# A change to a kernel

A Trainium2 kernel in Tile. Each change is traced through the code before it is run; then its result is given, and at the end why.

## The inputs

From the reference program:

~~~python
D_MODEL = 1024
BATCH = 1
SEQ = 1024
DEPTH = 1
CHUNK = 64
Q_BLOCK = 128
SB_HEADS = 8
SB_HEAD_DIM = 64
SB_WIDTH = SB_HEADS * SB_HEAD_DIM
GLA_HEADS = 4
GLA_KEY_WIDTH = D_MODEL // 2
GLA_VALUE_WIDTH = D_MODEL
GLA_DK = GLA_KEY_WIDTH // GLA_HEADS
GLA_DV = GLA_VALUE_WIDTH // GLA_HEADS
GLA_GATE_RANK = 16
GLA_GATE_TAU = 16.0
D_FF = 4 * D_MODEL
EPS = 1e-6
SPLIT_SIZES = (SB_WIDTH, SB_WIDTH, SB_WIDTH,
               GLA_KEY_WIDTH, GLA_KEY_WIDTH, GLA_VALUE_WIDTH, GLA_VALUE_WIDTH, GLA_GATE_RANK,
               D_MODEL, D_MODEL)
D_IN = 3 * SB_WIDTH + 2 * GLA_KEY_WIDTH + 2 * GLA_VALUE_WIDTH + GLA_GATE_RANK + 2 * D_MODEL
kernel_name = 'hybrid_stickbreak_gla_sqrelu_block'
_drawn_inputs = setup_inputs
def setup_inputs(seed: int = 0) -> dict:
    key = jax.random.key(seed)
    ks = jax.random.split(key, 16)
    f32 = jnp.float32
    def w(k, shape, fan_in):
        return jax.random.normal(k, shape, f32) * (fan_in ** -0.5)
    def gain(k, shape):
        return 1.0 + 0.02 * jax.random.normal(k, shape, f32)
    return {
        'x': jax.random.normal(ks[0], (BATCH, SEQ, D_MODEL), f32),
        'norm_mix': gain(ks[1], (DEPTH, D_MODEL)),
        'w_in': w(ks[2], (DEPTH, D_MODEL, D_IN), D_MODEL),
        'w_gate_up': w(ks[3], (DEPTH, GLA_GATE_RANK, GLA_KEY_WIDTH), GLA_GATE_RANK),
        'b_gate_up': 0.1 * jax.random.normal(ks[4], (DEPTH, GLA_KEY_WIDTH), f32),
        'gla_norm': gain(ks[5], (DEPTH, GLA_DV)),
        'w_proj_sb': w(ks[6], (DEPTH, SB_WIDTH, D_MODEL), SB_WIDTH),
        'w_proj_gla': w(ks[7], (DEPTH, GLA_VALUE_WIDTH, D_MODEL), GLA_VALUE_WIDTH),
        'w_out': w(ks[8], (DEPTH, D_MODEL, D_MODEL), D_MODEL),
        'norm_mlp': gain(ks[9], (DEPTH, D_MODEL)),
        'w_ff1': w(ks[10], (DEPTH, D_MODEL, D_FF), D_MODEL),
        'w_ff2': w(ks[11], (DEPTH, D_FF, D_MODEL), D_FF),
        'norm_final': gain(ks[12], (D_MODEL,)),
    }
def setup_inputs(seed=0):
    import zlib
    import numpy as np
    out = dict(_drawn_inputs(seed))
    spreads = {}
    factors = {'norm_mix': 3.29,
     'b_gate_up': 3.939,
     'gla_norm': 8.0,
     'norm_mlp': 10.855,
     'norm_final': 8.254}
    for name, (base, spread) in spreads.items():
        noise = np.random.default_rng([zlib.crc32(name.encode()), seed]).standard_normal(out[name].shape)
        drawn = base * np.exp(spread * noise) if base else spread * noise
        out[name] = __import__('jax').numpy.asarray(drawn.astype(out[name].dtype))
    for name, factor in factors.items():
        out[name] = (out[name] * factor).astype(out[name].dtype)
    return out
~~~

## The kernel

This version passes the check below. Parts that the changes do not touch are left out, as marked.

~~~python
from contextlib import ExitStack
import concourse.bass as bass
import concourse.tile as tile
from concourse import mybir
from concourse.masks import make_identity
from concourse._compat import with_exitstack
F32 = mybir.dt.float32
F32R = mybir.dt.float32r
I32 = mybir.dt.int32
AF = mybir.ActivationFunctionType
ALU = mybir.AluOpType
PSUM = bass.MemoryType.PSUM
DRAM = bass.MemoryType.DRAM
P = 128
T = 1024
D = 1024
NT = T // P
KT = D // P
HALF = 512
FF = 4096
NF = FF // P
EPS = 1e-6
SB_PAIRS = 4
SB_D = 64
G_HEADS = 4
DV = 256
RANK = 16
TAU = 16.0
LEVELS = (64, 32, 16, 8, 4, 2)
GLA_FILL = (1, 1, 0, 1, 1, 0, 1, 3)
VG_AHEAD = 1
VG_START = 2
MASK_AFTER = 4
WG_AFTER = 2
SB_GATES = (3, 2, 3)
SB_FILL = ((0, 1, 3, 2, 1, 2, 0, 1), (0, 1, 3, 1, 1, 1, 1, 1), (0, 1, 2, 2, 1, 2, 1, 1), (0, 2, 2, 2, 3, 1, 1, 1))
SBQ, SBK, SBV = 0, 512, 1024
GQ, GK, GV, GO, GL = 1536, 2048, 2560, 3584, 4608
GATE_A, GATE_B = 4624, 5648
@with_exitstack
def hybrid_block_kernel(ctx, tc, x, norm_mix, w_in, w_gate_up, b_gate_up, gla_norm, w_proj_sb, w_proj_gla,
                        w_out, norm_mlp, w_ff1, w_ff2, norm_final, out):
    nc = tc.nc
    x, out = x[0], out[0]
    w_in, w_gate_up, w_proj_sb, w_proj_gla = w_in[0], w_gate_up[0], w_proj_sb[0], w_proj_gla[0]
    w_out, w_ff1, w_ff2 = w_out[0], w_ff1[0], w_ff2[0]
    const = ctx.enter_context(tc.tile_pool(name="const", bufs=1))
    wp = ctx.enter_context(tc.tile_pool(name="wp", bufs=2))
    dram = ctx.enter_context(tc.tile_pool(name="dram", bufs=1, space=DRAM))
    small = ctx.enter_context(tc.tile_pool(name="small", bufs=4))
    nc.scalar.preload_act_table_set("natural_log_exp_and_others")
    ident = const.tile([P, P], F32, name="ident")
    make_identity(nc, ident)
    mhalf = const.tile([P, 1], F32, name="mhalf")
    nc.vector.memset(mhalf, -0.5)
    one = const.tile([P, 1], F32, name="one")
    nc.vector.memset(one, 1.0)
    mix_b = dram.tile([KT, P, T], F32, name="mix_b")
    gate_a = dram.tile([KT, P, T], F32, name="gate_a")
    gate_b = dram.tile([KT, P, T], F32, name="gate_b")
    o_gla = dram.tile([KT, P, T], F32, name="o_gla")
    x2_d = [dram.tile([P, D], F32, name=f"x2_d{tt}") for tt in range(NT)]
    def split_sb(hi, lo, src, hi_eng, lo_eng=nc.vector):
        if hi_eng is nc.scalar:
            nc.scalar.copy(out=hi, in_=src)
        else:
            hi_eng.tensor_copy(out=hi, in_=src)
        lo_eng.tensor_tensor(out=lo, in0=src, in1=hi.bitcast(F32), op=ALU.subtract)
    def load_w(shape, pieces, pool=None, tag="w", lo_eng=nc.vector, bufs=2):
        pool = pool or wp
        raw = wp.tile(shape, F32, tag="raw", name="raw", bufs=2)
        for dst, src in pieces(raw):
            nc.sync.dma_start(out=dst, in_=src)
        hi = pool.tile(shape, F32R, tag=tag + "hi", name="whi", bufs=bufs)
        lo = pool.tile(shape, F32R, tag=tag + "lo", name="wlo", bufs=bufs)
        split_sb(hi, lo, raw, nc.scalar, lo_eng)
        return hi, lo
    def load_cols(w, c0, nk=KT):
        return load_w([P, nk, P], lambda r: [(r, w[:, c0:c0 + P].rearrange("(k p) c -> p k c", p=P))])
    def load_nat(w, c0, pool=None, tag="w", lo_eng=nc.vector):
        return [load_w([P, 4, DV], lambda r: [(r, w[kh * 512:(kh + 1) * 512, c0:c0 + DV].rearrange("(k p) c -> p k c", p=P))],
                       pool=pool, tag=tag, lo_eng=lo_eng)
                for kh in range(2)]
    rstd_ins = []
    def rstd_of(ss, n):
        ms = small.tile([P, 1], F32, tag="ms", name="ms")
        if n == 1:
            nc.vector.tensor_scalar(out=ms, in0=ss, scalar1=EPS, scalar2=None, op0=ALU.add)
        else:
            nc.vector.scalar_tensor_tensor(out=ms, in0=ss[:, 0:1], scalar=EPS, in1=ss[:, 1:2], op0=ALU.add, op1=ALU.add)
        r = small.tile([P, 1], F32, tag="rstd", name="rstd")
        rstd_ins.append(nc.gpsimd.tensor_tensor(out=r, in0=ms, in1=mhalf, op=ALU.pow).ins)
        return r
    def square_sum(out, in_, ss, n):
        return nc.scalar.activation(out=out, in_=in_, func=AF.Square, scale=float(n) ** -0.5, accum_out=ss).ins
    def mm3(ps, sh, sl, mh, ml, first, last):
        nc.tensor.matmul(ps, lhsT=sh, rhs=mh, start=first, stop=False)
        nc.tensor.matmul(ps, lhsT=sh, rhs=ml, start=False, stop=False)
        nc.tensor.matmul(ps, lhsT=sl, rhs=mh, start=False, stop=last)
    big = ctx.enter_context(tc.tile_pool(name="big", bufs=1))
    def big_tiles(shape, name):
        return [tuple(big.tile(shape, F32R, tag=f"big_{t}{i}", name=f"{name}_{t}{i}") for t in ("hi", "lo")) for i in range(2)]
    ht = big_tiles([P, KT, HALF], "ht")
    ps_fill = ctx.enter_context(tc.tile_pool(name="ps_fill", bufs=2, space=PSUM))
    ps_stack = ExitStack()
    ps = ps_stack.enter_context(tc.tile_pool(name="ps", bufs=1, space=PSUM))
    def bank(shape, tag, bufs=1, name="bank"):
        return ps.tile(shape, F32, tag=tag, name=name, bufs=bufs)
    def transpose_hl(src, dst, tags, bufs=1):
        for kg in range(2):
            pt = (ps_fill if tags[kg] == "fill" else ps).tile([P, 4, P], F32, tag=tags[kg], name="pt", bufs=bufs)
            for j in range(4):
                nc.tensor.transpose(pt[:, j, :], src[kg][:, j * P:(j + 1) * P], ident)
            hi, lo = dst(kg)
            nc.scalar.copy(out=hi, in_=pt)
            nc.vector.tensor_tensor(out=lo, in0=pt, in1=hi.bitcast(F32), op=ALU.subtract)
    def proj_t(w, half):
        whi, wlo = w
        acc = ps_fill.tile([P, HALF], F32, tag="fill", name="mmt")
        hh, hl = ht[half]
        for k in range(KT):
            mm3(acc, whi[:, k, :], wlo[:, k, :], hh[:, k, :], hl[:, k, :], k == 0, k == KT - 1)
        return acc
    def proj_n(w, tt, n, ring="mm"):
        if ring == "fill":
            acc = ps_fill.tile([P, n], F32, tag="fill", name="mmn")
        else:
            acc = bank([P, n], "mm", 2, "mmn")
        sl = slice(tt % 4 * P, (tt % 4 + 1) * P)
        hh, hl = ht[tt // 4]
        per = KT // len(w)
        for k in range(KT):
            whi, wlo = w[k // per]
            mm3(acc, hh[:, k, sl], hl[:, k, sl], whi[:, k % per, :], wlo[:, k % per, :], k == 0, k == KT - 1)
        return acc
    stage = ctx.enter_context(tc.tile_pool(name="stage", bufs=2))
    fillers = []
    def fill(n=1):
        for _ in range(min(n, len(fillers))):
            fillers.pop(0)()
    def queue_unit(load, halves):
        w = []
        def half_unit(i):
            if not w:
                w.append(load())
            halves(w[0], i)
        for i in range(2):
            fillers.append(lambda i=i: half_unit(i))
    def queue_gate(c0, dst):
        def halves(w, half):
            acc = proj_t(w, half)
            raw = stage.tile([P, HALF], F32, tag="gate", name="gate", bufs=2)
            nc.scalar.copy(out=raw, in_=acc)
            nc.sync.dma_start(out=dst[:, half * HALF:(half + 1) * HALF], in_=raw)
        queue_unit(lambda: load_cols(w_in, c0), halves)
    gates = [(GATE_B + ct * P, gate_b[ct]) for ct in range(KT)] + [(GATE_A + ct * P, gate_a[ct]) for ct in range(KT)]
    gla_stack = ExitStack()
    gc = gla_stack.enter_context(tc.tile_pool(name="gc", bufs=1))
    gw = gla_stack.enter_context(tc.tile_pool(name="gw", bufs=1))
    NLEV = 7
    glow = gc.tile([96, T], F32R, name="glow")
    nc.gpsimd.memset(glow.bitcast(F32), 0.0)
    g_mix = []
    x_tiles = []
    norm_ins = dict(act=[], dve=[])
    def load_x(tt):
        halves = []
        for j in range(2):
            xt = gw.tile([P, HALF], F32, tag="lev", name="xt", bufs=NLEV)
            nc.sync.dma_start(out=xt, in_=x[tt * P:(tt + 1) * P, j * HALF:(j + 1) * HALF])
            halves.append(xt)
        x_tiles.append(halves)
    def norm_in(tt):
        halves = x_tiles[tt]
        ss = small.tile([P, 2], F32, tag="ss2", name="ss2")
        for j in range(2):
            junk = gw.tile([P, HALF], F32, tag="tmp", name="junk", bufs=2)
            ins = square_sum(junk, halves[j], ss[:, j:j + 1], D)
        norm_ins["act"].append(ins)
        r = rstd_of(ss, 2)
        for j in range(2):
            ins = nc.vector.scalar_tensor_tensor(out=halves[j], in0=halves[j], scalar=r, in1=g_mix[j], op0=ALU.mult, op1=ALU.mult)
        norm_ins["dve"].append(ins.ins)
        sl = slice(tt % 4 * P, (tt % 4 + 1) * P)
        hh, hl = ht[tt // 4]
        transpose_hl(halves, lambda kg: (hh[:, kg * 4:kg * 4 + 4, sl], hl[:, kg * 4:kg * 4 + 4, sl]),
                     (("sc", "tr"), ("st", "o"))[tt % 2])
    def load_vo(h, j, lo_eng=nc.vector):
        def pieces(r):
            rows = slice(2 * j * P, 2 * (j + 1) * P)
            return [(r[:, :, i * DV:(i + 1) * DV], w_in[rows, c0 + h * DV:c0 + (h + 1) * DV].rearrange("(k p) c -> p k c", p=P))
                    for i, c0 in enumerate((GV, GO))]
        return load_w([P, 2, 2 * DV], pieces, pool=gw, tag="wvo", lo_eng=lo_eng, bufs=4)
    load_x(0)
    for j in range(2):
        g = gw.tile([P, HALF], F32, tag="cs", name="g_mix", bufs=2)
        nc.scalar.dma_start(out=g, in_=norm_mix[0, j * HALF:(j + 1) * HALF].partition_broadcast(P))
        g_mix.append(g)
    load_x(1)
    norm_in(0)
    load_x(2)
    vo = [load_vo(0, j, (nc.vector, nc.vector)[j]) for j in range(2)]
    for tt in range(1, NT):
# ... lines 204 to 206 left out
        if tt in (1, 2):
            vo.append(load_vo(0, tt + 1, nc.gpsimd))
    with tc.issue_after(norm_ins["act"][WG_AFTER]):
        bias_g = gc.tile([P, G_HEADS], F32, name="bias_g")
        nc.scalar.dma_start(out=bias_g, in_=b_gate_up[0].rearrange("(h p) -> p h", p=P))
        gain = gc.tile([P, 2], F32, name="gain")
        nc.scalar.dma_start(out=gain, in_=gla_norm[0].rearrange("(j p) -> p j", p=P))
        wg_raw = gw.tile([96, 512], F32, tag="lev", name="wg_raw", bufs=NLEV)
        nc.gpsimd.memset(wg_raw, 0.0)
        for b0 in (0, 32, 64):
            nc.scalar.dma_start(out=wg_raw[b0:b0 + RANK, :], in_=w_gate_up)
    with tc.issue_after(norm_ins["dve"][WG_AFTER]):
        wg = gc.tile([96, 512], F32R, name="wg")
# ... lines 220 to 222 left out
    with tc.issue_after(rstd_ins[MASK_AFTER]):
        for H in (32, 16, 8, 4, 2, 1):
            nb = 64 // H
            mf = gw.tile([P, nb, H], F32, tag="on", name="mf", bufs=2)
            nc.gpsimd.memset(mf, 1.0)
            nc.gpsimd.affine_select(out=mf, in_=mf, pattern=[[-2 * H, nb], [0, H]], compare_op=ALU.is_ge,
                                    fill=0.0, base=0, channel_multiplier=1)
            nc.gpsimd.affine_select(out=mf, in_=mf, pattern=[[2 * H, nb], [0, H]], compare_op=ALU.is_ge,
                                    fill=0.0, base=H - 1, channel_multiplier=-1)
            mi = gc.tile([P, nb, H], I32, name=f"mask{H}")
            nc.vector.tensor_copy(out=mi, in_=mf)
            masks[H] = mi
        ones = gc.tile([P, P], F32R, name="ones")
        nc.gpsimd.memset(ones.bitcast(F32), 1.0)
    keep = gc.tile([P, 4, P], F32, name="keep")
    nc.gpsimd.memset(keep, 1.0)
    nc.gpsimd.memset(keep[:, :, 0:1], 0.0)
    wl_raw = gw.tile([P, KT, RANK], F32, tag="on", name="wl_raw", bufs=2)
    nc.scalar.dma_start(out=wl_raw, in_=w_in[:, GL:GL + RANK].rearrange("(k p) c -> p k c", p=P))
    wl = gw.tile([P, KT, 48], F32R, tag="lev", name="wl", bufs=NLEV)
    nc.gpsimd.memset(wl.bitcast(F32), 0.0)
    split_sb(wl[:, :, 0:RANK], wl[:, :, 32:48], wl_raw, nc.vector)
    def queue_gla_qk(h):
        res = [[None, None], [None, None]]
        def q_half(w, half):
            q1 = gw.tile([P, 4, 192], F32, tag="q1", name="q1", bufs=2)
            acc = proj_t(w, half)
            nc.scalar.mul(out=q1[:, :, 64:192], in_=acc.rearrange("p (c t) -> p c t", t=P), mul=float(P) ** -0.5)
            res[half][0] = q1
        def k_half(w, half):
            kT = gw.tile([P, 4, P], F32, tag="kT", name="kT", bufs=2)
            acc = proj_t(w, half)
            nc.scalar.copy(out=flat(kT), in_=acc)
            res[half][1] = kT
        n = len(fillers)
        queue_unit(lambda: load_cols(w_in, GQ + h * P), q_half)
        queue_unit(lambda: load_cols(w_in, GK + h * P), k_half)
        fillers[n:n + 4] = [fillers[n + i] for i in (0, 2, 1, 3)]
        return res
    def flat(ap):
        return ap.rearrange("p c t -> p (c t)")
    def gla_pre(h, half, q1, kT):
        qv = q1[:, :, 64:192]
        cs = gw.tile([P, 4, P], F32, tag="cs", name="cs", bufs=2)
        yp = bank([P, HALF], "mm", 2, "yp")
        nc.tensor.matmul(yp, lhsT=wg[:, h * P:(h + 1) * P], rhs=glow[:, half * HALF:(half + 1) * HALF],
                         start=True, stop=True)
        ab = gw.tile([P, HALF], F32, tag="tmp", name="ab", bufs=2)
        nc.scalar.activation(out=ab, in_=yp, func=AF.Abs, bias=bias_g[:, h:h + 1])
        nc.scalar.activation(out=ab, in_=ab, func=AF.Exp, scale=-1.0)
        nc.scalar.activation(out=ab, in_=ab, func=AF.Ln, bias=one)
        la = gw.tile([P, HALF], F32, tag="la", name="la", bufs=1)
        nc.vector.tensor_scalar(out=la, in0=yp, scalar1=bias_g[:, h:h + 1], scalar2=0.0, op0=ALU.add, op1=ALU.min)
        nc.vector.tensor_tensor(out=la, in0=la, in1=ab, op=ALU.subtract)
        nc.vector.tensor_tensor_scan(out=flat(cs), data0=flat(keep), data1=la, initial=0.0, op0=ALU.mult, op1=ALU.add)
        def fac(out, in_):
            nc.scalar.activation(out=out, in_=in_, func=AF.Exp, scale=1.0 / TAU)
# ... lines 280 to 284 left out
        e0 = gw.tile([P, 4, P], F32, tag="tmp", name="e0", bufs=2)
        fac(e0, cs)
        dec = gw.tile([P, 4], F32, tag="dec", name="dec", bufs=2)
        nc.vector.tensor_copy(out=dec, in_=e0[:, :, P - 1])
        nc.vector.tensor_tensor(out=e0, in0=e0, in1=qv, op=ALU.mult)
        qh_hi = gw.tile([P, 4, P], F32R, tag="qhh", name="qh_hi", bufs=1)
        qh_lo = gw.tile([P, 4, P], F32R, tag="qhl", name="qh_lo", bufs=1)
        split_sb(qh_hi, qh_lo, e0, nc.scalar)
        kh = gw.tile([P, 4, P], F32, tag="tmp", name="kh", bufs=2)
# ... lines 294 to 296 left out
        kt_hi = gw.tile([P, 4, P], F32R, tag="kth", name="kt_hi", bufs=1)
        kt_lo = gw.tile([P, 4, P], F32R, tag="ktl", name="kt_lo", bufs=1)
# ... lines 299 to 304 left out
        for H in LEVELS:
            L = gw.tile([P, 4, P], F32, tag="lev", name=f"lev{H}", bufs=NLEV)
            def blk(ap):
                return ap.rearrange("p c (b two i) -> p c b two i", two=2, i=H)
            def side(ap, r):
                return blk(ap)[:, :, :, r, :]
            def merged(ap, r):
                return flat(ap).rearrange("p (b two i) -> p b two i", two=2, i=H)[:, :, r, :]
# ... lines 313 to 320 left out
        near_hi = gw.tile([P, 4, 192], F32R, tag="nrh", name="near_hi", bufs=1)
        near_lo = gw.tile([P, 4, 192], F32R, tag="nrl", name="near_lo", bufs=1)
# ... lines 323 to 325 left out
    def gla_vg(c, w):
        both = proj_n(w, c, 2 * DV)
        acc, psg = both[:, 0:DV], both[:, DV:2 * DV]
        v_hi = gw.tile([P, DV], F32R, tag="vhi", name="v_hi", bufs=3)
        v_lo = gw.tile([P, DV], F32R, tag="vlo", name="v_lo", bufs=3)
        nc.scalar.copy(out=v_hi, in_=acc)
        nc.vector.tensor_tensor(out=v_lo, in0=acc, in1=v_hi.bitcast(F32), op=ALU.subtract)
        sg = gw.tile([P, DV], F32, tag="silu", name="sg", bufs=3)
# ... lines 334 to 340 left out
    def gla_core(h, c, pre, vg):
# ... lines 342 to 354 left out
        sT = gw.tile([P, P], F32, tag="sT", name="sT", bufs=2)
# ... lines 356 to 361 left out
        s_hi = gw.tile([P, P], F32R, tag="shi", name="s_hi", bufs=2)
        s_lo = gw.tile([P, P], F32R, tag="slo", name="s_lo", bufs=2)
# ... lines 364 to 369 left out
        if c < NT - 1:
            mm3(pk, kt_hi[:, j, :], kt_lo[:, j, :], v_hi, v_lo, True, True)
            sn = gw.tile([P, DV], F32, tag="state", name="sn", bufs=2)
# ... lines 373 to 377 left out
            n_hi = gw.tile([P, DV], F32R, tag="sthi", name="n_hi", bufs=2)
            n_lo = gw.tile([P, DV], F32R, tag="stlo", name="n_lo", bufs=2)
            split_sb(n_hi, n_lo, sn, nc.scalar)
            carry["state"] = (sn, n_hi, n_lo)
        on = gw.tile([P, DV], F32, tag="on", name="on", bufs=2)
        ss = small.tile([P, 1], F32, tag="ss", name="ss")
# ... lines 384 to 391 left out
        if c % 2 == 1:
            ot = gw.tile([P, 2, 256], F32, tag="ot", name="ot", bufs=2)
# ... lines 394 to 401 left out
    for half in range(2):
        sl = slice(half * HALF, (half + 1) * HALF)
        acc = bank([P, HALF], "mm", 2, "pgl")
# ... lines 405 to 407 left out
        gl = gw.tile([P, HALF], F32, tag="la", name="gl", bufs=1)
# ... lines 409 to 443 left out
    xlow = ctx.enter_context(tc.tile_pool(name="xlow", bufs=1))
    o_sb = [xlow.tile([P, T], F32, tag=f"x{p}", name=f"o_sb{p}") for p in range(SB_PAIRS)]
    sb_stack = ExitStack()
    sp = sb_stack.enter_context(tc.tile_pool(name="sp", bufs=1))
    ps = sb_stack.enter_context(tc.tile_pool(name="ps_sb", bufs=1, space=PSUM))
    rows = (slice(0, 64), slice(64, 128))
    def queue_sb_values(g, res):
        w = []
        def value(tt):
            if not w:
                w.append(load_nat(w_in, SBV + g * DV))
            acc = proj_n(w[0], tt, DV, "fill")
            v2 = sp.tile([P, 4, 2, SB_D], F32R, tag="v2", name="v2", bufs=10)
            src = acc.rearrange("p (h d) -> p h d", d=SB_D)
            nc.scalar.copy(out=v2[:, :, 0, :], in_=src)
            nc.vector.tensor_tensor(out=v2[:, :, 1, :], in0=src, in1=v2[:, :, 0, :].bitcast(F32), op=ALU.subtract)
            res.insert(0, v2)
        return [lambda tt=tt: (value(tt + 1), value(tt)) for tt in range(NT - 2, -1, -2)]
    def queue_sb_qk(p):
        qs, ks, kl = [], [], []
        def q_half(w, half):
            if not qs:
                qs.extend(sp.tile([P, T], F32R, tag=f"qs{e}", name="qs", bufs=2) for e in range(2))
            sl = slice(half * HALF, (half + 1) * HALF)
            acc = proj_t(w, half)
            for e in range(2):
                me, other = rows[e], rows[1 - e]
                nc.scalar.copy(out=qs[e][me, sl], in_=acc[me, :])
                nc.vector.tensor_tensor(out=qs[e][other, sl], in0=acc[me, :], in1=qs[e][me, sl].bitcast(F32),
                                        op=ALU.subtract)
        def k_half(w, half):
            if not ks:
                ks.extend(sp.tile([P, T], F32R, tag=f"ks{e}", name="ks", bufs=2) for e in range(2))
                kl.extend(sp.tile([P, T], F32R, tag=f"kl{e}", name="kl", bufs=2) for e in range(2))
# ... lines 478 to 490 left out
    def sb_step(p, tp, e, qk, vs):
# ... lines 492 to 495 left out
        for i in range(2):
# ... lines 497 to 499 left out
            beta = sp.tile([P, width], F32, tag=f"beta{i}", name="beta", bufs=2)
            fail = sp.tile([P, width], F32, tag=f"fail{i}", name="fail", bufs=1)
# ... lines 502 to 519 left out
        for j0 in range(0, nblk, 2):
            pt = bank([P, 2, 2, P], "tr", 2, "ptw")
            w_hi = sp.tile([P, 2, 2, P], F32R, tag="w_hi", name="w_hi", bufs=2)
            w_lo = sp.tile([P, 2, 2, P], F32R, tag="w_lo", name="w_lo", bufs=2)
            last = j0 + 2 == nblk
            todo = [(jj, i) for jj in range(2) for i in range(2) if not (j0 + jj == 2 * tp + 1 and i == 0)]
            for jj, i in todo:
                nc.tensor.transpose(pt[:, jj, i, :], ws[i][:, (j0 + jj) * P:(j0 + jj + 1) * P], ident)
            parts = [(0, slice(0, 2)), (1, slice(1, 2))] if last else [(slice(0, 2), slice(0, 2))]
            for a, b in parts:
                nc.scalar.copy(out=w_hi[:, a, b, :], in_=pt[:, a, b, :])
                nc.vector.tensor_tensor(out=w_lo[:, a, b, :], in0=pt[:, a, b, :], in1=w_hi[:, a, b, :].bitcast(F32),
                                        op=ALU.subtract)
            for jj in range(2):
                j = j0 + jj
                hd = (p % 2) * 2 + e
                vst = vs[j][:, hd].rearrange("p a d -> p (a d)")
                b = 1 if j == 2 * tp + 1 else 0
                dst = po[:, b * P:]
                nc.tensor.matmul(dst, lhsT=vst, rhs=w_hi[:, jj, b:, :].rearrange("p a t -> p (a t)"),
                                 start=j == 0, stop=False)
                nc.tensor.matmul(dst, lhsT=vst, rhs=w_lo[:, jj, b:, :].rearrange("p a t -> p (a t)"),
                                 start=False, stop=j == nblk - 1)
        me, other = rows[e], rows[1 - e]
        nc.scalar.copy(out=oraw[me, :], in_=po[other, :])
        nc.vector.tensor_tensor(out=oraw[me, :], in0=po[me, :], in1=oraw[me, :], op=ALU.add)
    def sb_core(p, qk, vs, n_must):
        steps = [(tp, e) for tp in reversed(range(NT // 2)) for e in range(2)]
        given = 0
        for (tp, e), n in zip(steps, SB_FILL[p]):
            sb_step(p, tp, e, qk, vs)
            fill(n)
            given += n
        fill(n_must - given)
    vals = [[], []]
    fillers.extend(queue_sb_values(0, vals[0]))
    qk = queue_sb_qk(0)
    fill(len(fillers))
    left = gates[n_gate:]
    for p in range(SB_PAIRS - 1):
        tail = fillers[:]
        fillers.clear()
        nxt = queue_sb_qk(p + 1)
        if p == 1:
            fillers.extend(queue_sb_values(1, vals[1]))
        n_must = len(fillers)
        fillers.extend(tail)
        for _ in range(min(SB_GATES[p], len(left) - 2)):
            queue_gate(*left.pop(0))
        sb_core(p, qk, vals[p // 2], n_must)
        qk = nxt
    n = len(fillers)
    while left:
        queue_gate(*left.pop(0))
    late = fillers[:n] + [f for i in range(2) for f in fillers[n + i::2]]
    bt = []
    def load_b(half):
        bt.append(tuple(big.tile([P, KT, HALF], F32R, tag=f"big_{t}{half}", name=f"bt_{t}{half}") for t in ("hi", "lo")))
        for k in range(0, KT, 2):
            raw = wp.tile([P, 2, HALF], F32, tag="raw", name="raw", bufs=2)
            nc.sync.dma_start(out=raw, in_=o_gla[k:k + 2, :, half * HALF:(half + 1) * HALF].rearrange("k p t -> p k t"))
            split_sb(bt[half][0][:, k:k + 2, :], bt[half][1][:, k:k + 2, :], raw, nc.scalar)
    def queue_b(ct):
        def halves(w, half):
            if len(bt) <= half:
                load_b(half)
            sl = slice(half * HALF, (half + 1) * HALF)
            sg = stage.tile([P, HALF], F32, tag="gate", name="sg", bufs=2)
            nc.sync.dma_start(out=sg, in_=gate_b[ct][:, sl])
            nc.scalar.activation(out=sg, in_=sg, func=AF.Sigmoid)
            acc = ps_fill.tile([P, HALF], F32, tag="fill", name="pb")
            bh, bl = bt[half]
            for k in range(KT):
                mm3(acc, w[0][:, k, :], w[1][:, k, :], bh[:, k, :], bl[:, k, :], k == 0, k == KT - 1)
            nc.vector.tensor_tensor(out=sg, in0=acc, in1=sg, op=ALU.mult)
            nc.sync.dma_start(out=mix_b[ct][:, sl], in_=sg)
        queue_unit(lambda: load_cols(w_proj_gla, ct * P), halves)
    fillers.clear()
    for ct in range(KT):
        queue_b(ct)
    for i in range(0, len(fillers), 4):
        fillers[i:i + 4] = [fillers[i + j] for j in (0, 2, 1, 3)]
    fillers[:0] = late
    sb_core(SB_PAIRS - 1, qk, vals[1], 0)
    sb_stack.close()
    ps = ctx.enter_context(tc.tile_pool(name="ps2", bufs=1, space=PSUM))
    wo_stack = ExitStack()
    wo_pool = wo_stack.enter_context(tc.tile_pool(name="wo_pool", bufs=1, side="right"))
    wo = []
    def load_wo(pool, k):
        raw = wp.tile([P, D], F32, tag="raw", name="raw", bufs=2)
        load = nc.sync.dma_start(out=raw, in_=w_out[k * P:(k + 1) * P, :]).ins
        hi, lo = (pool.tile([P, D], F32R, name=f"wo_{t}{k}") for t in ("hi", "lo"))
        split_sb(hi, lo, raw, nc.scalar)
        wo.append((hi, lo))
        return load
    mixt = big_tiles([P, 4, KT, P], "mixt")
    with tc.tile_pool(name="ap", bufs=1) as ap:
        oa_hi = ap.tile([P, SB_PAIRS, T], F32R, name="oa_hi")
        oa_lo = ap.tile([P, SB_PAIRS, T], F32R, name="oa_lo")
        for k in range(SB_PAIRS):
            for half in range(2):
                sl = slice(half * HALF, (half + 1) * HALF)
                split_sb(oa_hi[:, k, sl], oa_lo[:, k, sl], o_sb[k][:, sl], nc.scalar)
        fill(len(fillers))
        for ct in range(KT):
            if 1 < ct < 6:
                load_wo(wo_pool, ct - 2)
            whi, wlo = load_cols(w_proj_sb, ct * P, nk=4)
            for half in range(2):
                sl = slice(half * HALF, (half + 1) * HALF)
                ma = ap.tile([P, HALF], F32, tag="ma", name="ma", bufs=3)
                mb = ap.tile([P, HALF], F32, tag="mb", name="mb", bufs=3)
                nc.sync.dma_start(out=ma, in_=gate_a[ct][:, sl])
                nc.scalar.activation(out=ma, in_=ma, func=AF.Sigmoid)
                nc.sync.dma_start(out=mb, in_=mix_b[ct][:, sl])
                acc = bank([P, HALF], "mm", 4, "pa")
                for k in range(SB_PAIRS):
                    mm3(acc, whi[:, k, :], wlo[:, k, :], oa_hi[:, k, sl], oa_lo[:, k, sl], k == 0, k == SB_PAIRS - 1)
                nc.vector.tensor_tensor(out=ma, in0=acc, in1=ma, op=ALU.mult)
                nc.vector.tensor_tensor(out=ma, in0=ma, in1=mb, op=ALU.add)
                hi, lo = (m[:, :, ct, :] for m in mixt[half])
                m3 = ma.rearrange("p (a t) -> p a t", t=P)
                split_sb(hi, lo, m3, nc.scalar)
    x2 = []
    col_halves = (slice(0, HALF), slice(HALF, D))
    c_lo, c_hi = col_halves
    def load_x2(tt):
        x2.append(xlow.tile([P, D], F32, tag=f"x{tt % 4}", name=f"x2_{tt}"))
        return nc.sync.dma_start(out=x2[tt], in_=x[tt * P:(tt + 1) * P, :])
    def load_g(src):
        g = []
        for sl in col_halves:
            g.append(stage.tile([P, HALF], F32, tag="gate", name="g_row", bufs=2))
            nc.sync.dma_start(out=g[-1], in_=src[sl].partition_broadcast(P))
        return g
    def add(out, in0, in1, eng=nc.vector):
        eng.tensor_tensor(out=out, in0=in0, in1=in1, op=ALU.add)
    def sub(out, in0, in1, eng=nc.vector):
        eng.tensor_tensor(out=out, in0=in0, in1=in1, op=ALU.subtract)
    def bank4(n, name):
        pool = ps_fill if n % 2 else ps
        return pool.tile([P, HALF], F32, tag="fill" if n % 2 else "tr", name=name, bufs=2)
    fp = ctx.enter_context(tc.tile_pool(name="fp", bufs=1))
    hp_stack = ExitStack()
    hp = hp_stack.enter_context(tc.tile_pool(name="hp", bufs=1))
    def fp_half(tag, bufs=2):
        return fp.tile([P, HALF], F32, tag=tag, name=tag, bufs=bufs)
    def norm_tiles(tt):
        if tt >= 6:
            hn = xlow.tile([P, D], F32, tag=f"x{tt - 6}", name="hn_low")
            return [hn[:, sl] for sl in col_halves]
        if tt in (2, 3):
            return [fp_half("a21"), fp_half("s1")]
        hn = hp.tile([P, D], F32, tag="hn", name="hn", bufs=4)
        return [hn[:, sl] for sl in col_halves]
    wo_pool = wo_stack.enter_context(tc.tile_pool(name="wo_pool2", bufs=1, side="right"))
    for k in range(4, KT):
        last_load = load_wo(wo_pool, k)
    with tc.issue_after(last_load):
        for tt in range(4):
            load_x2(tt)
        g_mlp = load_g(norm_mlp[0])
    hns = []
    parts = []
    for t2 in range(NT // 2):
        accs = []
        todo = [(tt, ch) for tt in (2 * t2, 2 * t2 + 1) for ch in range(2)]
        for tt, ch in todo:
            accs.append(bank([P, HALF], "mm", 4, "pw"))
        order = [(k, i) for k in range(KT) for i in range(4)] if t2 == 0 else [(k, i) for i in range(4) for k in range(KT)]
        for k, i in order:
            tt, ch = todo[i]
            mh, ml = mixt[tt // 4]
            sl = col_halves[ch]
            mm3(accs[i], mh[:, tt % 4, k, :], ml[:, tt % 4, k, :], wo[k][0][:, sl], wo[k][1][:, sl], k == 0, k == KT - 1)
        for tt in (2 * t2, 2 * t2 + 1):
            sums = small.tile([P, 2], F32, tag="ss2", name="sums")
            hn = norm_tiles(tt)
            for ch, sl in enumerate(col_halves):
                acc = accs[(tt % 2) * 2 + ch]
                add(x2[tt][:, sl], acc, x2[tt][:, sl])
                last_square = square_sum(hn[ch], x2[tt][:, sl], sums[:, ch:ch + 1], D)
            last_store = nc.sync.dma_start(out=x2_d[tt], in_=x2[tt]).ins
            if tt == 4:
                hold = (last_square, last_store)
            r = rstd_of(sums, 2)
            for ch, sl in enumerate(col_halves):
                nc.vector.scalar_tensor_tensor(out=hn[ch], in0=x2[tt][:, sl], scalar=r, in1=g_mlp[ch],
                                               op0=ALU.mult, op1=ALU.mult)
            hns.append(hn)
            if tt < 4:
                load_x2(tt + 4)
        if t2 == 1:
            ha, hb = (big.tile([P, 4, KT, P], F32R, tag=f"big_{t}0", name=f"h2t_{t}") for t in ("hi", "lo"))
# ... lines 715 to 717 left out
        for tt in range(2 * t2, 2 * t2 + 2):
# ... lines 719 to 721 left out
            st = hp.tile([P, HALF], F32, tag="st", name="st", bufs=2) if tt < 6 else fp_half("s2")
# ... lines 723 to 729 left out
    sop = sop_stack.enter_context(tc.tile_pool(name="sop", bufs=1, side="right"))
    sbig = [big.tile([P, 2, 4, 4, P], F32R, tag=f"big_{t}1", name=f"s_{t}") for t in ("hi", "lo")]
    s_ops = [tuple(b[:, i] for b in sbig) for i in range(2)]
    s_ops += [tuple(sop.tile([P, 4, 4, P], F32R, name=f"s_{t}{i}") for t in ("hi", "lo")) for i in range(2, 5)]
    n_tr = 0
    def transpose_part(j, o):
        nonlocal n_tr
        pt = bank4(n_tr, "pt").rearrange("p (k c) -> p k c", c=P)
        n_tr += 1
        for k in range(4):
            nc.tensor.transpose(pt[:, k, :], parts[j][o][:, k * P:(k + 1) * P], ident)
        hi, lo = (t[:, j] for t in s_ops[o])
        nc.scalar.copy(out=hi, in_=pt)
        sub(lo, pt, hi.bitcast(F32))
    def op_k(o):
        if o == "A11":
            return lambda k: (ha[:, :, k, :], hb[:, :, k, :])
        if o == "A12":
            return lambda k: (ha[:, :, 4 + k, :], hb[:, :, 4 + k, :])
        return lambda k: tuple(t[:, :, k, :] for t in s_ops[("S2", "S3", "S1", "A22", "S4").index(o)])
    n_pr = 0
    def product_steps(w, o):
        acc = bank([P, HALF], "mm", 4, "pq")
        mv = op_k(o)
        for k in range(4):
            (wh, wl_), (mh, ml) = (t[:, k, :] for t in w), mv(k)
            for i, (st_, mv_) in enumerate(((wh, mh), (wh, ml), (wl_, mh))):
                nc.tensor.matmul(acc, lhsT=st_, rhs=mv_, start=k == 0 and i == 0, stop=k == 3 and i == 2)
                yield acc
# ... lines 759 to 773 left out
    def ring(shape, dtype, kind):
        i = kind == "raw"
        pool = pools2[n_st[i] % len(pools2)]
        if kind != "whi":
            n_st[i] += 1
        return pool.tile(shape, dtype, tag=kind, name=kind, bufs=2)
    def pair(srcs):
        whi = ring([P, 2, 4, P], F32R, "whi")
        wlo = ring([P, 2, 4, P], F32R, "wlo")
        if srcs[0].shape[1] == 2:
            split_sb(whi, wlo, srcs[0], nc.scalar)
        else:
            for i, src in enumerate(srcs):
                split_sb(whi[:, i], wlo[:, i], src, nc.scalar)
        return [(whi[:, i], wlo[:, i]) for i in range(2)]
    aops = {o: dram.tile([NF // 2, P, HALF], F32, name=f"aop_{o}") for o in ("A11", "A12", "A22", "S1", "S2", "S3", "S4")}
    n_low = 0
    def low_tile(shape, name):
        nonlocal n_low
        n_low += 1
        return xlow.tile(shape, F32, tag=f"x{(n_low + 1) % 4}", name=name)
    def ff1_first(g, w):
        c = low_tile([P, 2, HALF], "c11")
        nc.scalar.copy(out=c[:, 1], in_=product(w[0], "A11"))
        add(c[:, 0], product(w[1], "A12"), c[:, 1])
        return c
    lead = []
    def lead_weights(g):
        raw = wp.tile([P, 2, 4, P], F32, tag="raw", name="raw", bufs=2)
        nc.sync.dma_start(out=raw, in_=w_ff1[:, g * 2 * P:(g * 2 + 1) * P].rearrange("(h k p) c -> p h k c", p=P, h=2))
        return pair((raw,))
# ... lines 805 to 817 left out
    def temp(tag, shape=(P, HALF)):
        return sop.tile(list(shape), F32, tag=tag, name=tag)
    def ff1_prep(g):
        raw = []
# ... lines 822 to 836 left out
    def ff1(g, w1, wt, tb, b22):
        def relu_sq(c):
            nc.vector.scalar_tensor_tensor(out=c, in0=c, scalar=0.0, in1=c, op0=ALU.max, op1=ALU.mult)
        def store(o, c):
            nc.sync.dma_start(out=aops[o][g], in_=c)
# ... lines 842 to 856 left out
        else:
            a12, a22 = (stage.tile([P, HALF], F32, tag="gate", name="c2", bufs=2) for _ in range(2))
        add(a22, pc, u3)
        relu_sq(a22)
        store("A22", a22)
        w22 = pair((b22,))[0]
        a21 = fp_half("a21")
        add(a21, product(t4_, "A22"), u3)
        relu_sq(a21)
        s1 = fp_half("s1")
        add(s1, a21, a22, nc.gpsimd)
        store("S1", s1)
        sub(a21, a11, a21, nc.gpsimd)
        store("S3", a21)
        s2 = fp_half("s2")
        sub(s2, s1, a11, nc.gpsimd)
        store("S2", s2)
        add(a12, product(w22, "S4"), p5)
        relu_sq(a12)
        store("A12", a12)
        s4 = fp_half("s4", 1)
        sub(s4, a12, s2, nc.gpsimd)
        store("S4", s4)
    LEAD = 4
    with tc.issue_after(hold[0]), tc.issue_after(hold[1]):
        steps = lead_steps()
        with tc.manual_schedule(engines={mybir.EngineType.PE}):
            for n in range(20):
                if n == 10:
                    hp_stack.close()
                    pools2.append(ctx.enter_context(tc.tile_pool(name="s2", bufs=1)))
# ... lines 888 to 890 left out
                for _ in range(24 * LEAD // 20 + (n % 5 != 0)):
                    next(steps, None)
            for _ in steps:
                pass
    for g in range(NF // 2):
        ff1(g, *(ready if g == 0 else ff1_prep(g)))
    sop_stack.close()
    r3_stack = ctx.enter_context(tc.tile_pool(name="r3", bufs=1, side="right"))
    xf = ctx.enter_context(tc.tile_pool(name="xf", bufs=1))
    def resident(name, pool, tags):
        return [pool.tile([P, 8, HALF], F32, tag=t, name=f"{name}{i}") for i, t in enumerate(tags)]
    def load_b(out, kk, dd, k):
        f = 2 * k + kk
        nc.sync.dma_start(out=out, in_=w_ff2[f * P:(f + 1) * P, col_halves[dd]])
    NK = NF // 2
    TAIL = 3
    n_ring = 0
    def product2(n, o, b_of, tail=False):
        nonlocal n_ring
        accs = [bank([P, HALF], "mm", 4, "pp") if n % 2 == 0 else bank4(i, "pp") for i in range(4)]
        held = []
        for k in range(NK):
            pool = pools2[n_ring % 2]
            n_ring += 1
            raw = pool.tile([P, 2, HALF], F32, tag="raw", name="raw", bufs=2)
            load = nc.sync.dma_start(out=raw[:, 0], in_=aops[o][k]).ins
            with tc.issue_after(load):
                b = b_of(k, raw[:, 1])
            hi = pool.tile([P, 2, HALF], F32R, tag="whi", name="whi", bufs=2)
            lo = pool.tile([P, 2, HALF], F32R, tag="wlo", name="wlo", bufs=2)
            if b is None:
                nc.scalar.copy(out=hi, in_=raw)
                sub(lo, raw, hi.bitcast(F32))
            else:
                nc.scalar.copy(out=hi[:, 0], in_=raw[:, 0])
                sub(lo[:, 0], raw[:, 0], hi[:, 0].bitcast(F32))
                split_sb(hi[:, 1], lo[:, 1], b, nc.scalar)
            held.append((k, hi, lo))
            if tail and NK - TAIL <= k < NK - 1:
                continue
            for i in range(4):
                for kk, hi, lo in held:
                    sl = slice(i * P, (i + 1) * P)
                    mm3(accs[i], hi[:, 0, sl], lo[:, 0, sl], hi[:, 1], lo[:, 1], kk == 0, kk == NK - 1)
            held = []
        return accs
    def streamed(kk, dd):
        return lambda k, raw: load_b(raw, kk, dd, k)
    r1 = resident("r1", big, ("big_hi0", "big_lo0"))
    r2 = resident("r2", big, ("big_hi1", "big_lo1"))
    r3 = resident("r3", r3_stack, ("r3a", "r3b"))
    def at(r, k):
        return r[k // 8][:, k % 8]
    def b11(k, raw):
        load_b(at(r1, k), 0, 0, k)
        return at(r1, k)
    def t1(k, raw):
        load_b(at(r2, k), 0, 1, k)
        sub(at(r1, k), at(r2, k), at(r1, k))
        return at(r1, k)
    def t2(k, raw):
        load_b(at(r3, k), 1, 1, k)
        sub(at(r1, k), at(r3, k), at(r1, k))
        return at(r1, k)
    def t3(k, raw):
        sub(at(r2, k), at(r3, k), at(r2, k))
        return at(r2, k)
    def t4(k, raw):
        load_b(raw, 1, 0, k)
        sub(at(r1, k), raw, at(r1, k))
        return at(r1, k)
    u = [fp_half(t) for t in ("a21", "s1") for _ in range(2)]
    v = xf.tile([P, 4, HALF], F32, name="v")
    xh = xf.tile([P, 4, D], F32, name="x3_0")
    x3 = [xh[:, i] for i in range(4)]
    def load_x3(tt):
        nc.sync.dma_start(out=x3[tt], in_=x2_d[tt])
    def b11x(k, raw):
        if k % 4 == 3:
            load_x3(k // 4)
        return b11(k, raw)
    def t3x(k, raw):
        if k % 4 == 0:
            tt = 4 + k // 4
            x3.append(low_tile([P, D], f"x3_{tt}"))
            load_x3(tt)
        return t3(k, raw)
# ... lines 978 to 981 left out
    for i in range(4):
        nc.scalar.copy(out=u[i], in_=p1[i])
        add(v[:, i], p1[i], v[:, i])
        add(x3[i][:, c_lo], v[:, i], x3[i][:, c_lo])
    p5 = product2(2, "S1", t1)
    for i in range(4):
        nc.scalar.copy(out=v[:, i], in_=p5[i])
        add(x3[i][:, c_hi], p5[i], x3[i][:, c_hi])
    p6 = product2(3, "S2", t2)
    for i in range(4):
        add(u[i], p6[i], u[i])
        add(x3[i][:, c_hi], u[i], x3[i][:, c_hi])
    g_fin = load_g(norm_final)
    p7 = product2(4, "S3", t3x)
    for i in range(4):
        add(u[i], p7[i], u[i])
        add(v[:, i], u[i], v[:, i])
        for sl, src in ((c_hi, v[:, i]), (c_lo, u[i])):
            add(x3[4 + i][:, sl], src, x3[4 + i][:, sl])
    def finish(tt, acc, ch):
        xt = x3[tt]
        tsl = slice(tt * P, (tt + 1) * P)
        sums = small.tile([P, 2], F32, tag="ss2", name="sums")
        now, other = col_halves[ch], col_halves[1 - ch]
        square_sum(v[:, tt % 4], xt[:, other], sums[:, 0:1], D)
        nc.gpsimd.tensor_tensor(out=xt[:, other], in0=xt[:, other], in1=g_fin[1 - ch], op=ALU.mult)
        add(xt[:, now], acc, xt[:, now])
        square_sum(acc, xt[:, now], sums[:, 1:2], D)
        nc.vector.tensor_tensor(out=xt[:, now], in0=xt[:, now], in1=g_fin[ch], op=ALU.mult)
        r = rstd_of(sums, 2)
        nc.scalar.mul(out=xt[:, other], in_=xt[:, other], mul=r)
        nc.sync.dma_start(out=out[tsl, other], in_=xt[:, other])
        nc.vector.tensor_scalar(out=xt[:, now], in0=xt[:, now], scalar1=r, scalar2=None, op0=ALU.mult)
        nc.scalar.dma_start(out=out[tsl, now], in_=xt[:, now])
    p4 = product2(5, "A22", t4)
    for i in range(4):
        finish(4 + i, p4[i], 0)
    p3 = product2(6, "S4", lambda k, raw: at(r3, k), tail=True)
    for i in range(4):
        finish(i, p3[i], 1)
_INS = ['x', 'norm_mix', 'w_in', 'w_gate_up', 'b_gate_up', 'gla_norm', 'w_proj_sb', 'w_proj_gla', 'w_out',
        'norm_mlp', 'w_ff1', 'w_ff2', 'norm_final']
_OUTS = [((1, 1024, 1024), 'float32')]
def kernel(**inputs):
    import numpy as _np
    import concourse.bacc as _bacc
    import concourse.tile as _tile
    from concourse import mybir as _mybir
    from concourse.bass_utils import run_bass_kernel_spmd as _run
    nc = _bacc.Bacc("TRN2", target_bir_lowering=False, num_devices=1)
    arrays, args = {}, []
    for name in _INS:
        a = _np.ascontiguousarray(inputs[name])
        arrays[f"in_{name}_dram"] = a
        args.append(nc.dram_tensor(f"in_{name}_dram", a.shape, _mybir.dt.from_np(a.dtype), kind="ExternalInput").ap())
    for i, (shape, dtype) in enumerate(_OUTS):
        dt = _mybir.dt.from_np(_np.dtype(dtype))
        args.append(nc.dram_tensor(f"out_{i}_dram", shape, dt, kind="ExternalOutput").ap())
    with _tile.TileContext(nc, schedule_with_timeline_sim=True) as tc:
        hybrid_block_kernel(tc, *args)
    r = _run(nc, [arrays], core_ids=[0])
    return r.results[0]["out_0_dram"]
~~~

## The check

Each version is built for the chip and then run in the instruction-level simulator with its race detector on. The run must end, and the outputs must be finite and agree with the reference within bounds. A version can fail by a data race, a semaphore race, a deadlock, NaN or inf, wrong values, a read of memory that it has not written, or a refusal by the build. The simulator fills memory that was never written with NaN and refuses most reads of bytes that still belong to an earlier tile. Tile gives a tile its slot at its first write; tiles of one tag take their slots in the order in which the code first writes them, while other ready work may be reordered; a deadlock over slots is found when the kernel is built. The race detector takes semaphore waits and drains, with what follows from them, as order. Queue order serves between TensorE's matmuls and transposes, except in the row-tile case below; on another engine it does not order a compute instruction's write after an earlier compute instruction's read, whatever the distance. It also counts as data races, when nothing orders them, two engines on one PSUM bank and 32-partition quadrant, reads included; two matmuls from different row tiles of one tiling mode into one bank and quadrant; and two Pool instructions in which different Q7 cores both read or both write the same 16 partitions, the cores being counted from each operand's start partition. A wait on an engine's compute instruction covers its earlier compute instructions. Most reads of SBUF or PSUM bytes last written under another tensor's name are refused, padding included.

## Change 1, to the kernel above

~~~diff
--- before.py
+++ after.py
@@ -167,7 +167,8 @@
         halves = []
         for j in range(2):
             xt = gw.tile([P, HALF], F32, tag="lev", name="xt", bufs=NLEV)
-            nc.sync.dma_start(out=xt, in_=x[tt * P:(tt + 1) * P, j * HALF:(j + 1) * HALF])
+            queue = nc.scalar if tt == 0 and j == 1 else nc.sync
+            queue.dma_start(out=xt, in_=x[tt * P:(tt + 1) * P, j * HALF:(j + 1) * HALF])
             halves.append(xt)
         x_tiles.append(halves)
     def norm_in(tt):
@@ -192,9 +193,15 @@
                     for i, c0 in enumerate((GV, GO))]
         return load_w([P, 2, 2 * DV], pieces, pool=gw, tag="wvo", lo_eng=lo_eng, bufs=4)
     load_x(0)
-    for j in range(2):
+    ones_row = gw.tile([1, P], F32, tag="ktl", name="ones_row", bufs=1)
+    nc.vector.memset(ones_row, 1.0)
+    for j, tag in enumerate(("qhh", "qhl")):
+        g_raw = gw.tile([1, HALF], F32, tag=tag, name="g_raw", bufs=1)
+        nc.scalar.dma_start(out=g_raw, in_=norm_mix[:, j * HALF:(j + 1) * HALF])
+        pg = bank([P, HALF], "mm", 2, "pg")
+        nc.tensor.matmul(pg, lhsT=ones_row, rhs=g_raw, start=True, stop=True)
         g = gw.tile([P, HALF], F32, tag="cs", name="g_mix", bufs=2)
-        nc.scalar.dma_start(out=g, in_=norm_mix[0, j * HALF:(j + 1) * HALF].partition_broadcast(P))
+        nc.vector.tensor_copy(out=g, in_=pg)
         g_mix.append(g)
     load_x(1)
     norm_in(0)
@@ -593,7 +600,10 @@
                 mm3(acc, w[0][:, k, :], w[1][:, k, :], bh[:, k, :], bl[:, k, :], k == 0, k == KT - 1)
             nc.vector.tensor_tensor(out=sg, in0=acc, in1=sg, op=ALU.mult)
             nc.sync.dma_start(out=mix_b[ct][:, sl], in_=sg)
+        n = len(fillers)
         queue_unit(lambda: load_cols(w_proj_gla, ct * P), halves)
+        units.update({fillers[n + i]: (ct, i) for i in range(2)})
+    units = {}
     fillers.clear()
     for ct in range(KT):
         queue_b(ct)
@@ -621,8 +631,17 @@
             for half in range(2):
                 sl = slice(half * HALF, (half + 1) * HALF)
                 split_sb(oa_hi[:, k, sl], oa_lo[:, k, sl], o_sb[k][:, sl], nc.scalar)
-        fill(len(fillers))
+        joint = {units[f] for f in fillers if f in units}
+        print("joint", len(joint), len(fillers))
+        for f in fillers:
+            if f not in units:
+                f()
+        fillers.clear()
+        for half in range(2):
+            if len(bt) <= half:
+                load_b(half)
         for ct in range(KT):
+            wb = load_cols(w_proj_gla, ct * P) if any((ct, h) in joint for h in range(2)) else None
             if 1 < ct < 6:
                 load_wo(wo_pool, ct - 2)
             whi, wlo = load_cols(w_proj_sb, ct * P, nk=4)
@@ -632,7 +651,16 @@
                 mb = ap.tile([P, HALF], F32, tag="mb", name="mb", bufs=3)
                 nc.sync.dma_start(out=ma, in_=gate_a[ct][:, sl])
                 nc.scalar.activation(out=ma, in_=ma, func=AF.Sigmoid)
-                nc.sync.dma_start(out=mb, in_=mix_b[ct][:, sl])
+                if (ct, half) in joint:
+                    nc.sync.dma_start(out=mb, in_=gate_b[ct][:, sl])
+                    nc.scalar.activation(out=mb, in_=mb, func=AF.Sigmoid)
+                    accb = ps_fill.tile([P, HALF], F32, tag="fill", name="pb")
+                    for k in range(KT):
+                        mm3(accb, wb[0][:, k, :], wb[1][:, k, :], bt[half][0][:, k, :], bt[half][1][:, k, :],
+                            k == 0, k == KT - 1)
+                    nc.vector.tensor_tensor(out=mb, in0=accb, in1=mb, op=ALU.mult)
+                else:
+                    nc.sync.dma_start(out=mb, in_=mix_b[ct][:, sl])
                 acc = bank([P, HALF], "mm", 4, "pa")
                 for k in range(SB_PAIRS):
                     mm3(acc, whi[:, k, :], wlo[:, k, :], oa_hi[:, k, sl], oa_lo[:, k, sl], k == 0, k == SB_PAIRS - 1)
@@ -1007,11 +1035,11 @@
         nc.gpsimd.tensor_tensor(out=xt[:, other], in0=xt[:, other], in1=g_fin[1 - ch], op=ALU.mult)
         add(xt[:, now], acc, xt[:, now])
         square_sum(acc, xt[:, now], sums[:, 1:2], D)
-        nc.vector.tensor_tensor(out=xt[:, now], in0=xt[:, now], in1=g_fin[ch], op=ALU.mult)
         r = rstd_of(sums, 2)
         nc.scalar.mul(out=xt[:, other], in_=xt[:, other], mul=r)
         nc.sync.dma_start(out=out[tsl, other], in_=xt[:, other])
-        nc.vector.tensor_scalar(out=xt[:, now], in0=xt[:, now], scalar1=r, scalar2=None, op0=ALU.mult)
+        nc.vector.scalar_tensor_tensor(out=xt[:, now], in0=xt[:, now], scalar=r, in1=g_fin[ch],
+                                       op0=ALU.mult, op1=ALU.mult)
         nc.scalar.dma_start(out=out[tsl, now], in_=xt[:, now])
     p4 = product2(5, "A22", t4)
     for i in range(4):
~~~

### Trace

1. Hunks in order.
 - `load_x`: the second half of x tile 0 moves from the sync queue to the scalar queue; tag "lev".
 - Norm gain: new `ones_row` [1,128] in tag "ktl" and `g_raw` [1,512] in "qhh" and "qhl". A K=1 matmul goes into a "mm" bank `pg`, and a vector copy fills `g_mix` in "cs".
 - `queue_b`: records its two filler closures in the dict `units`.
 - Before the `ct` loop: `fill(len(fillers))` is removed. Fillers not in `units` are run, the rest are recorded as `joint`, and `bt` is loaded if missing.
 - Inside the `ct` loop: `wb` is loaded in the "w" ring, `gate_b` goes into `mb`, `accb` into the "fill" ring, and `bt[half]` is read.
 - `finish`: two vector instructions become one `scalar_tensor_tensor`.

2. `load_x`. `queue = nc.scalar if tt == 0 and j == 1 else nc.sync` keeps the same destination and source. Tile tracks the write to `xt`, so `square_sum` still waits for it. Closed.

3. Norm gain operands. `norm_mix` is not stripped of its first axis, so `norm_mix[:, j*512:(j+1)*512]` is [1,512], matching `g_raw`. `ones_row` is written by `nc.vector.memset(ones_row, 1.0)` and `g_raw` by its DMA, both under their own names, before the matmul. With lhsT [1,128] and rhs [1,512] the product is [128,512] with K=1, and each element is 1.0 times the gain. The output is 512 fp32 values, exactly one bank, written with `start=True`. The Trainium skill lists VectorE as able to read PSUM, so `nc.vector.tensor_copy(out=g, in_=pg)` is legal.

4. Slots of hunk 2. Could `ones_row` block `kt_lo`, which shares tag "ktl" at bufs=1? Its last reader is the second `pg` matmul, which depends on the memset, a DMA and a bank. The "mm" ring has two banks and `pg` takes both, each released after a vector copy that nothing later holds. `qh_hi` and `qh_lo` come later in "qhh" and "qhl". The new tiles are smaller per partition than the tiles already sharing those tags, so the pool does not grow. Both `pg` matmuls start at partition 0, hence one row tile. Closed.

5. `units`. `units = {}` stands after the `def` but before the first `queue_b(ct)` call, so the closure finds it. `queue_unit` appends two distinct lambdas and `fillers[n + i]` picks both. The later permutation `(0, 2, 1, 3)` moves the lambdas without changing their identity. `load_b` is redefined with four arguments only later, so the new `load_b(half)` reaches the first definition. No fault at trace time.

6. How many units remain as `joint`? There are 8 × 2 = 16 units, with `late` put in front of them. `sb_core(SB_PAIRS - 1, qk, vals[1], 0)` fills by `SB_FILL[3]`, which is 0+2+2+2+3+1+1+1 = 12; the closing `fill(0 - 12)` does nothing. `n_gate` is in left-out lines, so the length of `late` is unknown. Even with `late` empty at most 12 of the 16 units run, and at least 4 remain. In the permuted order the last four are (6,0), (7,0), (6,1), (7,1). So `joint` always holds (7,0) and (7,1).

7. Slots of `bt` and `mixt`. `bt` is made with `tag=f"big_{t}{half}"`. `mixt = big_tiles([P, 4, KT, P], "mixt")` makes its tiles with `tag=f"big_{t}{i}"`. Both lie in pool `big` with bufs=1, so `bt[0]` and `mixt[0]` share the slots big_hi0 and big_lo0, and `bt[1]` and `mixt[1]` share the other two. Before the change `fill(len(fillers))` finished every reader of `bt` ahead of the first `mixt` write. That line is the one removed.

8. First trip, ct=0, half=0. The trip ends with `split_sb(hi, lo, m3, nc.scalar)`, where `hi` is `mixt[0][0][:, :, 0, :]`. This is the first write of `mixt[0]`, so it needs slot big_hi0. That slot is held by `bt[0]` until all its accessors are done, and step 6 puts one of them at ct=7: `mm3(accb, wb[0][:, k, :], ..., bt[half][0][:, k, :], ...)` with half=0. Question: can the ct=7 matmul go ahead while the ct=0 split waits?

9. Follow the rings with the (0,0) split waiting. `ma` has bufs=3 and its tile for (0,0) is read by that split, so it is held. The (0,1) split waits likewise on `bt[1]`, whose last reader is (7,1), and the (1,0) split writes `mixt[0]` too. All three `ma` slots are therefore held by (0,0), (0,1) and (1,0). The DMA into `ma` for (1,1) gets no slot.

10. Middle trip. Without `ma` (1,1), its multiply `in0=acc, in1=ma` and add `in0=ma, in1=mb` cannot run. `mb`, with bufs=3, recycles the slots of (0,0), (0,1) and (1,0), since their adds ran, and then holds (1,1), (2,0) and (2,1). The tile for (3,0) has no slot. "mm" has four banks here: `pa` for (1,1), (2,0), (2,1) and (3,0) fill them, and each waits for a `ma` multiply.

11. Last trip. `wb` for ct=7 needs the "whi"/"wlo" ring of two, shared by `load_cols` in every trip. The weights of ct=3 are still needed by `pa` for (3,1), which has no bank. The ring therefore stops soon after ct=3, and the weights of ct=7 are never loaded. Reordering ready work does not help, because tiles of one tag are first written in code order. So `accb` (7,0) waits on the "w" ring, that on a `pa` bank, that on `ma`, that on the (0,0) split, that on the release of `bt[0]`, and that on `accb` (7,0). The cycle closes for any `joint` containing (7,0), which step 6 made certain.

12. Remaining places. Skipping non-unit fillers before the loop changes only the order of gate stores and `mix_b` work. A joint unit never reads `mix_b`; a unit already run stored it earlier. `accb` uses the "fill" ring of two at one bank each. In `finish`, `scalar_tensor_tensor` computes (x·r)·g in place with `r` [P,1] and SBUF operands. Its write to `xt[:, now]` comes after `square_sum` through `r`, so it is ordered.

13. Weighing. Hunks 1, 2 and 6 close. The deferral of `bt` reads into the loop that first writes `mixt` in the same single-buffered slots gives a wait cycle on every schedule, found when slots are allocated during the build. No values are produced before it. The forecast is a deadlock over the big_hi0 and big_lo0 slots.

Verdict before the run: it deadlocks (chance of passing: 4 in 100).

### Result

The version deadlocked.

~~~text
DeadlockException: Deadlock detected!
Tile ma_9034 (needed by I-9036, InstDMACopy from kernel.py::652) is waiting for a slot of tag 'ma' (without tag= or offset=, a tile's tag is its name) of pool 'ap' (bufs=3); all of that tag's slots are held by ma_8962, ma_8984, ma_9012.
Tile mixt_hi0_8931 (needed by I-8982, InstTensorCopy from kernel.py::65) is waiting for a slot of tag 'big_hi0' of pool 'big' (bufs=1); all of that tag's slots are held by bt_hi0_8431.
Tile mixt_hi1_8933 (needed by I-9004, InstTensorCopy from kernel.py::65) is waiting for a slot of tag 'big_hi1' of pool 'big' (bufs=1); all of that tag's slots are held by bt_hi1_8571.
Tile mb_9125 (needed by I-9128, InstDMACopy from kernel.py::663) is waiting for a slot of tag 'mb' (without tag= or offset=, a tile's tag is its name) of pool 'ap' (bufs=3); all of that tag's slots are held by mb_9035, mb_9069, mb_9091.
Tile pa_9151 (needed by I-9152, InstMatmult from kernel.py::97) is waiting for a slot of tag 'mm' of pool 'ps2' (bufs=4); all of that tag's slots are held by pa_9039, pa_9073, pa_9095, pa_9129.
Tile whi_9286 (needed by I-9288, InstTensorCopy from kernel.py::65) is waiting for a slot of tag 'whi' (without tag= or offset=, a tile's tag is its name) of pool 'wp' (bufs=2); all of that tag's slots are held by whi_9120, whi_9182.
Tile raw_9400 (needed by I-9401, InstDMACopy from kernel.py::73) is waiting for a slot of tag 'raw' (without tag= or offset=, a tile's tag is its name) of pool 'wp' (bufs=2); all of that tag's slots are held by raw_9284, raw_9296.
If the tiles on a line above must be live at the same time, raise bufs= for their tag or give some of them another tag.
  line 1068, in kernel: with _tile.TileContext(nc, schedule_with_timeline_sim=True) as tc:
~~~

## Trying a fix

Steps 7 to 11 found it: mixt_hi0_8931 waits for bt_hi0_8431, mixt_hi1_8933 for bt_hi1_8571, and the rings of ma, mb, pa, whi and raw back up behind them. The last `bt` reads must precede the first `mixt` write, with their products kept in SBUF.

~~~diff
--- before.py
+++ after.py
@@ -641,6 +641,23 @@
             if len(bt) <= half:
                 load_b(half)
+        prod = {}
         for ct in range(KT):
-            wb = load_cols(w_proj_gla, ct * P) if any((ct, h) in joint for h in range(2)) else None
+            if not any((ct, h) in joint for h in range(2)):
+                continue
+            wb = load_cols(w_proj_gla, ct * P)
+            row = xlow.tile([P, T], F32, tag=f"x{ct % 4}", name=f"prod{ct}")
+            for half in range(2):
+                if (ct, half) in joint:
+                    sl = slice(half * HALF, (half + 1) * HALF)
+                    pb = row[:, sl]
+                    nc.sync.dma_start(out=pb, in_=gate_b[ct][:, sl])
+                    nc.scalar.activation(out=pb, in_=pb, func=AF.Sigmoid)
+                    accb = ps_fill.tile([P, HALF], F32, tag="fill", name="pb")
+                    for k in range(KT):
+                        mm3(accb, wb[0][:, k, :], wb[1][:, k, :], bt[half][0][:, k, :], bt[half][1][:, k, :],
+                            k == 0, k == KT - 1)
+                    nc.vector.tensor_tensor(out=pb, in0=accb, in1=pb, op=ALU.mult)
+                    prod[ct, half] = pb
+        for ct in range(KT):
             if 1 < ct < 6:
                 load_wo(wo_pool, ct - 2)
@@ -649,16 +666,10 @@
                 sl = slice(half * HALF, (half + 1) * HALF)
                 ma = ap.tile([P, HALF], F32, tag="ma", name="ma", bufs=3)
-                mb = ap.tile([P, HALF], F32, tag="mb", name="mb", bufs=3)
                 nc.sync.dma_start(out=ma, in_=gate_a[ct][:, sl])
                 nc.scalar.activation(out=ma, in_=ma, func=AF.Sigmoid)
-                if (ct, half) in joint:
-                    nc.sync.dma_start(out=mb, in_=gate_b[ct][:, sl])
-                    nc.scalar.activation(out=mb, in_=mb, func=AF.Sigmoid)
-                    accb = ps_fill.tile([P, HALF], F32, tag="fill", name="pb")
-                    for k in range(KT):
-                        mm3(accb, wb[0][:, k, :], wb[1][:, k, :], bt[half][0][:, k, :], bt[half][1][:, k, :],
-                            k == 0, k == KT - 1)
-                    nc.vector.tensor_tensor(out=mb, in0=accb, in1=mb, op=ALU.mult)
+                if (ct, half) in prod:
+                    mb = prod[ct, half]
                 else:
+                    mb = ap.tile([P, HALF], F32, tag="mb", name="mb", bufs=3)
                     nc.sync.dma_start(out=mb, in_=mix_b[ct][:, sl])
                 acc = bank([P, HALF], "mm", 4, "pa")
~~~

Every `bt` read now precedes the loop that writes `mixt`, so the cycle is cut. The products take the slots x0 to x3, which `o_sb` leaves after its splits, so SBUF does not grow. The message's tile numbers fit eight joint units, ct 4 to 7, one row per tag; a ninth would put two live rows on one tag. The K=1 gain matmul and `finish` are the remaining risk. Chance of passing: 84 in 100.

The patched version passed the check.

The run confirms that the deadlock is gone and that the version passes with the gain matmul, the scalar-queue load and the fused multiply in `finish`; no run tested those alone, and the patched version was not run on a chip. The patch cures the fault and keeps the joint products in SBUF, giving up, in code order, the interleaving of `bt` matmuls with the `mixt` loop. The try's "must precede" holds only while both share slots, and then slot by slot; keeping the products in SBUF is a choice, since the first kernel stored them in `mix_b`. The four `x` tags give each joint row a slot of its own only while the joint units span at most four values of `ct`; that count depends on `n_gate`, which is set in left-out lines, and the try infers it from the message's tile numbers.

## Why change 1 failed

A slot passes to its next tile only when every access to the old one is done, so no such access may depend on the new tile's write, directly or through a ring. The message states the wait for a slot of a tag; first writes of one tag keep code order. Before the change `fill(len(fillers))` stood ahead of the `ct` loop and put every `bt` reader before the first `mixt` write.

On a chip. The build stops while the instructions are being ordered, so no program exists and nothing reaches a chip.

The trace in hindsight. The forecast was right, by the true cause. Steps 7 to 11 decided it.



Two side remarks are wrong, and neither bears on the verdict. Step 4 calls the new tiles "smaller per partition" than those sharing their tags: that holds for `ones_row`, but `g_raw` with 512 fp32 values is as large as `qh_hi`; the pool still does not grow. Step 12 speaks of "Skipping non-unit fillers": the code runs those and defers the units. Nor does that change "only the order": a joint unit's store to `mix_b` and the load from it are gone.

To carry over. When work is deferred past a point where another tile that needs the same slot is first written, check whether the deferred reads of the old tile come after that write in code order and whether the rings between them can hold every trip in between.
